# First full version of the two-layer SGU / pool / PEER forward pass, with hand-placed semaphores and overlaid SBUF scopes

A Trainium2 kernel in raw Bass, reviewed for correctness before it was run.

## The reference

~~~python
import jax, jax.numpy as jnp
from jax import lax
import numpy as np
D_MODEL = 1024
BATCH = 1
SEQ = 256
DEPTH = 2
GRID_W = 64
CTX_LEN = 256
N_MIXERS = 3
MOD_CHUNKS = 6
NORM_EPS = 1e-6
SGU_CHUNK = 128
SGU_WIDTH = 2 * D_MODEL
SGU_GROUPS = 8
SGU_GROUP_DIM = SGU_WIDTH // SGU_GROUPS
POOL_WINDOWS = (2, 4, 8, 16)
POOL_WIDTH = D_MODEL
POOL_GROUPS = len(POOL_WINDOWS)
POOL_GROUP_DIM = POOL_WIDTH // POOL_GROUPS
HEAD_DIM = 128
N_Q_HEADS = D_MODEL // HEAD_DIM
N_KV_HEADS = 2
Q_PER_KV = N_Q_HEADS // N_KV_HEADS
AXIS_DIM = HEAD_DIM // 2
ROPE_THETA = 10000.0
ATTN_BLOCK = 128
PEER_HEADS = 8
PEER_KEYS = 128
PEER_EXPERTS = PEER_KEYS * PEER_KEYS
PEER_TOPK = 16
PEER_QDIM = 256
PEER_HALF = PEER_QDIM // 2
PEER_CHUNK = 128
kernel_name = 'hybrid_diffusion_sgu_pool_gqa_peer'
def _rmsnorm(x, gain):
    xf = x.astype(jnp.float32)
    y = xf * lax.rsqrt(jnp.mean(xf * xf, axis=-1, keepdims=True) + NORM_EPS)
    return (y * gain.astype(jnp.float32)).astype(x.dtype)
def _modulate(x, gain, shift, scale):
    return _rmsnorm(x, gain) * (1 + scale) + shift
def _gelu(x):
    return jax.nn.gelu(x, approximate=False)
def _sgu_mixer(h, w_in, v_gain, w_s, b_s, w_out):
    bsz, length, _ = h.shape
    z = _gelu(h @ w_in)
    u, v = z[..., :SGU_WIDTH], z[..., SGU_WIDTH:]
    v = _rmsnorm(v, v_gain).reshape(bsz, length // SGU_CHUNK, SGU_CHUNK, SGU_GROUPS, SGU_GROUP_DIM)
    sv = jnp.einsum('gpq,bnqgd->bnpgd', w_s, v) + b_s.T[:, :, None]
    return (u * sv.reshape(bsz, length, SGU_WIDTH)) @ w_out
def _pool_mixer(h, w_in, w_grp, scale, w_out):
    bsz, length, _ = h.shape
    z = (h @ w_in).astype(jnp.float32).reshape(bsz, length, POOL_GROUPS, POOL_GROUP_DIM)
    cs = jnp.concatenate([jnp.zeros_like(z[:, :1]), jnp.cumsum(z, axis=1)], axis=1)
    t = jnp.arange(length)[:, None]
    half = jnp.array(POOL_WINDOWS, dtype=jnp.int32)[None, :] // 2
    lo = jnp.clip(t - half, 0, length)
    hi = jnp.clip(t + half, 0, length)
    gidx = jnp.arange(POOL_GROUPS)[None, :]
    cnt = (hi - lo).astype(jnp.float32)[None, :, :, None]
    pooled = (cs[:, hi, gidx] - cs[:, lo, gidx]) / cnt - z
    y = jnp.einsum('blgc,gcd->blgd', pooled, w_grp.astype(jnp.float32)).reshape(bsz, length, POOL_WIDTH)
    y = (y * scale.astype(jnp.float32)).astype(h.dtype)
    return y @ w_out
def _axial_rope_tables(length):
    rows = length // GRID_W
    r, col = jnp.meshgrid(jnp.arange(rows), jnp.arange(GRID_W), indexing='ij')
    pos = jnp.stack([r.reshape(-1), col.reshape(-1)], axis=-1).astype(jnp.float32)
    freqs = ROPE_THETA ** (-jnp.arange(0, AXIS_DIM, 2, dtype=jnp.float32) / AXIS_DIM)
    ang = pos[:, :, None] * freqs
    return jnp.cos(ang), jnp.sin(ang)
def _apply_axial_rope(x, cos, sin):
    xf = x.astype(jnp.float32).reshape(*x.shape[:-1], 2, AXIS_DIM)
    x1, x2 = xf[..., :AXIS_DIM // 2], xf[..., AXIS_DIM // 2:]
    c = cos[None, :, None]
    s = sin[None, :, None]
    out = jnp.concatenate([x1 * c - x2 * s, x2 * c + x1 * s], axis=-1)
    return out.reshape(x.shape).astype(x.dtype)
def _attend(q, k, v):
    s = jnp.einsum('bqhgd,bkhd->bhgqk', q, k).astype(jnp.float32) * (HEAD_DIM ** -0.5)
    p = jax.nn.softmax(s, axis=-1).astype(v.dtype)
    return jnp.einsum('bhgqk,bkhd->bqhgd', p, v)
def _attn_mixer(h_lat, h_ctx, w_qkv, q_gain, k_gain, w_o, need_ctx):
    def project(h):
        b, l, _ = h.shape
        qkv = h @ w_qkv
        nq, nk = N_Q_HEADS * HEAD_DIM, N_KV_HEADS * HEAD_DIM
        q = _rmsnorm(qkv[..., :nq].reshape(b, l, N_Q_HEADS, HEAD_DIM), q_gain)
        k = _rmsnorm(qkv[..., nq:nq + nk].reshape(b, l, N_KV_HEADS, HEAD_DIM), k_gain)
        v = qkv[..., nq + nk:].reshape(b, l, N_KV_HEADS, HEAD_DIM)
        return q, k, v
    bsz, length, _ = h_lat.shape
    ctx_len = h_ctx.shape[1]
    q_lat, k_lat, v_lat = project(h_lat)
    q_ctx, k_ctx, v_ctx = project(h_ctx)
    cos, sin = _axial_rope_tables(length)
    q_lat = _apply_axial_rope(q_lat, cos, sin).reshape(bsz, length, N_KV_HEADS, Q_PER_KV, HEAD_DIM)
    k_lat = _apply_axial_rope(k_lat, cos, sin)
    keys = jnp.concatenate([k_lat, k_ctx], axis=1)
    vals = jnp.concatenate([v_lat, v_ctx], axis=1)
    qb = q_lat.reshape(bsz, length // ATTN_BLOCK, ATTN_BLOCK, N_KV_HEADS, Q_PER_KV, HEAD_DIM).swapaxes(0, 1)
    o = lax.map(lambda blk: _attend(blk, keys, vals), qb)
    y_lat = o.swapaxes(0, 1).reshape(bsz, length, N_Q_HEADS * HEAD_DIM) @ w_o
    y_ctx = None
    if need_ctx:
        qc = q_ctx.reshape(bsz, ctx_len, N_KV_HEADS, Q_PER_KV, HEAD_DIM)
        y_ctx = _attend(qc, k_ctx, v_ctx).reshape(bsz, ctx_len, N_Q_HEADS * HEAD_DIM) @ w_o
    return y_lat, y_ctx
def _peer(h, w_q, k1, k2, u_tab, v_tab):
    n_tok = h.shape[0]
    q = (h @ w_q).reshape(n_tok, PEER_HEADS, PEER_QDIM)
    s1 = jnp.einsum('thd,hnd->thn', q[..., :PEER_HALF], k1).astype(jnp.float32)
    s2 = jnp.einsum('thd,hnd->thn', q[..., PEER_HALF:], k2).astype(jnp.float32)
    v1, i1 = lax.top_k(s1, PEER_TOPK)
    v2, i2 = lax.top_k(s2, PEER_TOPK)
    cand = (v1[..., :, None] + v2[..., None, :]).reshape(n_tok, PEER_HEADS, PEER_TOPK * PEER_TOPK)
    cidx = (i1[..., :, None] * PEER_KEYS + i2[..., None, :]).reshape(n_tok, PEER_HEADS, PEER_TOPK * PEER_TOPK)
    best, pos = lax.top_k(cand, PEER_TOPK)
    eidx = jnp.take_along_axis(cidx, pos, axis=-1)
    gate = jax.nn.softmax(best, axis=-1).astype(h.dtype)
    def block(args):
        hc, ic, gc = args
        act = jnp.einsum('chkd,cd->chk', jnp.take(u_tab, ic, axis=0), hc)
        return jnp.einsum('chk,chkd->cd', _gelu(act) * gc, jnp.take(v_tab, ic, axis=0))
    nb = n_tok // PEER_CHUNK
    out = lax.map(block, (h.reshape(nb, PEER_CHUNK, -1),
                          eidx.reshape(nb, PEER_CHUNK, PEER_HEADS, PEER_TOPK),
                          gate.reshape(nb, PEER_CHUNK, PEER_HEADS, PEER_TOPK)))
    return out.reshape(n_tok, -1)
def setup_inputs(seed: int = 0) -> dict:
    key = jax.random.key(seed)
    ks = iter(jax.random.split(key, 32))
    def nrm(shape, scale):
        return jax.random.normal(next(ks), shape, jnp.float32) * scale
    d = D_MODEL
    n_sgu = len(range(0, DEPTH, N_MIXERS))
    n_pool = len(range(1, DEPTH, N_MIXERS))
    n_attn = len(range(2, DEPTH, N_MIXERS))
    qkv_w = (N_Q_HEADS + 2 * N_KV_HEADS) * HEAD_DIM
    return {
        'x': nrm((BATCH, SEQ, d), 1.0),
        'c': nrm((BATCH, d), 1.0),
        'ctx': nrm((BATCH, CTX_LEN, d), 1.0),
        'c_ctx': nrm((d,), 1.0),
        'ada_w': nrm((DEPTH, d, MOD_CHUNKS * d), 0.5 * d ** -0.5),
        'ada_b': nrm((DEPTH, MOD_CHUNKS * d), 0.02),
        'norm1_g': 1.0 + nrm((DEPTH, d), 0.05),
        'norm2_g': 1.0 + nrm((DEPTH, d), 0.05),
        'sgu_w_in': nrm((n_sgu, d, 2 * SGU_WIDTH), d ** -0.5),
        'sgu_v_gain': 1.0 + nrm((n_sgu, SGU_WIDTH), 0.05),
        'sgu_w_s': nrm((n_sgu, SGU_GROUPS, SGU_CHUNK, SGU_CHUNK), SGU_CHUNK ** -0.5),
        'sgu_b_s': 1.0 + nrm((n_sgu, SGU_GROUPS, SGU_CHUNK), 0.05),
        'sgu_w_out': nrm((n_sgu, SGU_WIDTH, d), SGU_WIDTH ** -0.5),
        'pool_w_in': nrm((n_pool, d, POOL_WIDTH), d ** -0.5),
        'pool_w_grp': nrm((n_pool, POOL_GROUPS, POOL_GROUP_DIM, POOL_GROUP_DIM), POOL_GROUP_DIM ** -0.5),
        'pool_scale': 1.0 + nrm((n_pool, POOL_WIDTH), 0.05),
        'pool_w_out': nrm((n_pool, POOL_WIDTH, d), POOL_WIDTH ** -0.5),
        'attn_w_qkv': nrm((n_attn, d, qkv_w), d ** -0.5),
        'attn_q_gain': 1.0 + nrm((n_attn, HEAD_DIM), 0.05),
        'attn_k_gain': 1.0 + nrm((n_attn, HEAD_DIM), 0.05),
        'attn_w_o': nrm((n_attn, N_Q_HEADS * HEAD_DIM, d), (N_Q_HEADS * HEAD_DIM) ** -0.5),
        'peer_w_q': nrm((DEPTH, d, PEER_HEADS * PEER_QDIM), d ** -0.5),
        'peer_k1': nrm((DEPTH, PEER_HEADS, PEER_KEYS, PEER_HALF), PEER_HALF ** -0.5),
        'peer_k2': nrm((DEPTH, PEER_HEADS, PEER_KEYS, PEER_HALF), PEER_HALF ** -0.5),
        'peer_u': nrm((DEPTH, PEER_EXPERTS, d), d ** -0.5),
        'peer_v': nrm((DEPTH, PEER_EXPERTS, d), PEER_HEADS ** -0.5),
        'final_gain': 1.0 + nrm((d,), 0.05),
    }
def reference(x, c, ctx, c_ctx, ada_w, ada_b, norm1_g, norm2_g, sgu_w_in, sgu_v_gain, sgu_w_s, sgu_b_s,
              sgu_w_out, pool_w_in, pool_w_grp, pool_scale, pool_w_out, attn_w_qkv, attn_q_gain, attn_k_gain,
              attn_w_o, peer_w_q, peer_k1, peer_k2, peer_u, peer_v, final_gain):
    bsz, seq, d = x.shape
    ctx_len = ctx.shape[1]
    x_lat, x_ctx = x, ctx
    for i in range(DEPTH):
        kind, j = i % N_MIXERS, i // N_MIXERS
        need_ctx = i < DEPTH - 1
        mod_lat = jnp.split((jax.nn.silu(c) @ ada_w[i] + ada_b[i])[:, None, :], MOD_CHUNKS, axis=-1)
        mod_ctx = jnp.split((jax.nn.silu(c_ctx) @ ada_w[i] + ada_b[i])[None, None, :], MOD_CHUNKS, axis=-1)
        h_lat = _modulate(x_lat, norm1_g[i], mod_lat[0], mod_lat[1])
        h_ctx = _modulate(x_ctx, norm1_g[i], mod_ctx[0], mod_ctx[1]) if (need_ctx or kind == 2) else None
        y_ctx = None
        if kind == 0:
            y_lat = _sgu_mixer(h_lat, sgu_w_in[j], sgu_v_gain[j], sgu_w_s[j], sgu_b_s[j], sgu_w_out[j])
            if need_ctx:
                y_ctx = _sgu_mixer(h_ctx, sgu_w_in[j], sgu_v_gain[j], sgu_w_s[j], sgu_b_s[j], sgu_w_out[j])
        elif kind == 1:
            y_lat = _pool_mixer(h_lat, pool_w_in[j], pool_w_grp[j], pool_scale[j], pool_w_out[j])
            if need_ctx:
                y_ctx = _pool_mixer(h_ctx, pool_w_in[j], pool_w_grp[j], pool_scale[j], pool_w_out[j])
        else:
            y_lat, y_ctx = _attn_mixer(h_lat, h_ctx, attn_w_qkv[j], attn_q_gain[j], attn_k_gain[j],
                                       attn_w_o[j], need_ctx)
        x_lat = x_lat + mod_lat[2] * y_lat
        if need_ctx:
            x_ctx = x_ctx + mod_ctx[2] * y_ctx
        f_lat_in = _modulate(x_lat, norm2_g[i], mod_lat[3], mod_lat[4]).reshape(bsz * seq, d)
        if need_ctx:
            f_ctx_in = _modulate(x_ctx, norm2_g[i], mod_ctx[3], mod_ctx[4]).reshape(bsz * ctx_len, d)
            f = _peer(jnp.concatenate([f_lat_in, f_ctx_in], axis=0), peer_w_q[i], peer_k1[i], peer_k2[i],
                      peer_u[i], peer_v[i])
            f_lat = f[:bsz * seq]
            x_ctx = x_ctx + mod_ctx[5] * f[bsz * seq:].reshape(bsz, ctx_len, d)
        else:
            f_lat = _peer(f_lat_in, peer_w_q[i], peer_k1[i], peer_k2[i], peer_u[i], peer_v[i])
        x_lat = x_lat + mod_lat[5] * f_lat.reshape(bsz, seq, d)
    return _rmsnorm(x_lat, final_gain)
_drawn_inputs = setup_inputs
def setup_inputs(seed=0):
    import zlib
    import numpy as np
    out = dict(_drawn_inputs(seed))
    spreads = {}
    factors = {'norm2_g': 2.966, 'sgu_v_gain': 4.01, 'sgu_b_s': 4.168, 'pool_scale': 4.04}
    for name, (base, spread) in spreads.items():
        noise = np.random.default_rng([zlib.crc32(name.encode()), seed]).standard_normal(out[name].shape)
        drawn = base * np.exp(spread * noise) if base else spread * noise
        out[name] = __import__('jax').numpy.asarray(drawn.astype(out[name].dtype))
    for name, factor in factors.items():
        out[name] = (out[name] * factor).astype(out[name].dtype)
    return out
~~~

## The kernel

A first version; none has passed the check yet.

The kernel runs the latent path of both layers on one core with the token axis in the free dimension. All large weights except ada stream through four raw slots, and each is split into a high and a low float32r half, so that three fast matmuls stand in for one fp32 product. PEER is computed densely: gelu of all 16384 expert activations goes into `R`, one-hot matmuls build a gate grid per token that multiplies `R`, and the product is contracted with the streamed value table. SBUF is shared between the mixer, top-k, expert and output phases by opening and closing allocation scopes.

~~~python
from contextlib import ExitStack
import concourse.bass as bass
import numpy as np
from concourse import mybir
P = 128
D = 1024
KT = D // P
T = 256
TT = T // P
LAYERS = 2
CHUNKS = 6
EPS = 1e-6
SGU_W = 2048
SGU_FT = SGU_W // P
SGU_G = 8
HEADS = 8
KEYS = 128
TOPK = 16
HK = HEADS * TOPK
PG = 4
PAD = 8
EXP_TILES = KEYS
RAW = 4
BANKS = 4
HALF = 512
GRP = 4
NGRP = T // GRP
STREAM = [("w_in", 0, 32), ("w_out", 0, 16), ("w_q", 0, 16), ("u", 0, EXP_TILES), ("v", 0, EXP_TILES),
          ("p_in", 1, 8), ("p_out", 1, 8), ("w_q", 1, 16), ("u", 1, EXP_TILES), ("v", 1, EXP_TILES)]
BASE = {}
TOTAL = 0
for _name, _layer, _tiles in STREAM:
    BASE[_name, _layer] = TOTAL
    TOTAL += _tiles
def build(nc, xt_d, c_d, ada_d, adab_d, n1_d, n2_d, fg_d, w_in_d, vg_d, ws_d, bs_d, w_out_d, p_in_d, p_grp_d,
          ps_d, p_out_d, w_q_d, k1_d, k2_d, u_d, v_d, out_d):
    fp32, f32r, u32 = mybir.dt.float32, mybir.dt.float32r, mybir.dt.uint32
    ALU, ACT, AX = mybir.AluOpType, mybir.ActivationFunctionType, mybir.AxisListType
    ds = bass.ds
    stream_dram = {("w_in", 0): w_in_d, ("w_out", 0): w_out_d, ("p_in", 1): p_in_d, ("p_out", 1): p_out_d}
    for layer in range(LAYERS):
        stream_dram["w_q", layer] = w_q_d[layer]
        stream_dram["u", layer] = u_d[layer]
        stream_dram["v", layer] = v_d[layer]
    ctx = ExitStack()
    with ctx:
        def sb(name, shape, dt=fp32, at=None):
            return (at or ctx).enter_context(nc.sbuf_tensor(name, shape, dt))
        def sem(name):
            return ctx.enter_context(nc.semaphore(name))
        XT = sb("XT", [P, KT, T])
        hH = sb("hH", [P, KT, T], f32r)
        hL = sb("hL", [P, KT, T], f32r)
        raw = [sb(f"raw{s}", [P, KT * P]) for s in range(RAW)]
        wH = [sb(f"wH{s}", [P, HALF], f32r) for s in range(4)]
        wL = [sb(f"wL{s}", [P, HALF], f32r) for s in range(4)]
        gateH = [sb(f"gateH{s}", [P, T], f32r) for s in range(2)]
        gateL = [sb(f"gateL{s}", [P, T], f32r) for s in range(2)]
        mod = sb("mod", [P, LAYERS * CHUNKS * KT])
        adab = sb("adab", [P, LAYERS * CHUNKS * KT])
        n1 = sb("n1", [P, LAYERS * KT])
        n2 = sb("n2", [P, LAYERS * KT])
        fg = sb("fg", [P, KT])
        vg = sb("vg", [P, SGU_FT])
        ps = sb("ps", [P, KT])
        csT = sb("csT", [P, KT])
        gs = sb("gs", [P, 5, KT])
        eps = sb("eps", [P, 1])
        mean_w = sb("mean_w", [P, P])
        ident = sb("ident", [P, P])
        iota = sb("iota", [P, KEYS])
        iota_k = sb("iota_k", [P, TOPK])
        rstd = sb("rstd", [P, T])
        std = sb("std", [P, T])
        tick = sb("tick", [P, 4])
        ssq = sb("ssq", [P, 2])
        sel = sb("sel", [P, 3, TT, HK])
        selT = sb("selT", [P, 3, T])
        with ExitStack() as mix:
            UV = sb("UV", [P, 32, T], at=mix)
            vtok = sb("vtok", [P, TT, SGU_W], at=mix)
            gH = sb("gH", [P, SGU_FT, T], f32r, at=mix)
            gL = sb("gL", [P, SGU_FT, T], f32r, at=mix)
            sq = sb("sq", [P, KT, T], at=mix)
            hf = sb("hf", [P, KT, T], at=mix)
            bs = sb("bs", [P, SGU_G, P], at=mix)
            ws = sb("ws", [P, SGU_G, P], at=mix)
            keys = sb("keys", [P, 2, HEADS, KEYS], at=mix)
            Z = sb("Z", [P, KT, PAD + T + PAD], at=mix)
        with ExitStack() as tk:
            sb("under_topk", [P, 80 * T], at=tk)
            S = sb("S", [P, TT, 2 * HEADS, KEYS], at=tk)
            C = sb("C", [P, HEADS, TOPK * TOPK], at=tk)
            M = sb("M", [P, HK // 2, TOPK], at=tk)
            top_v = sb("top_v", [P, TT, 2 * HEADS, TOPK], at=tk)
            top_i = sb("top_i", [P, TT, 2 * HEADS, TOPK], u32, at=tk)
            top_f = sb("top_f", [P, TT, 2 * HEADS, TOPK], at=tk)
            best = sb("best", [P, TT, HEADS, TOPK], at=tk)
            pos = sb("pos", [P, TT, HEADS, TOPK], u32, at=tk)
            pos_ab = sb("pos_ab", [P, 2, TT, HK], u32, at=tk)
            ab = sb("ab", [P, 2, TT, HK], at=tk)
            ex = sb("ex", [P, TT, HEADS, TOPK], at=tk)
            zsum = sb("zsum", [P, TT * HEADS], at=tk)
        with ExitStack() as rr:
            R = sb("R", [P, EXP_TILES, T], at=rr)
        with ExitStack() as oo:
            otok = sb("otok", [P, TT, D], at=oo)
        oneA = [sb(f"oneA{s}", [P, GRP, KEYS]) for s in range(2)]
        oneB = [sb(f"oneB{s}", [P, GRP, KEYS]) for s in range(2)]
        ring = [ctx.enter_context(nc.psum_tensor(f"ring{b}", [P, 512], fp32)) for b in range(BANKS)]
        O = [ctx.enter_context(nc.psum_tensor(f"O{b}", [P, 512], fp32)) for b in range(4)]
        s_small = sem("s_small")
        s_const = sem("s_const")
        s_silu = sem("s_silu")
        s_ada = [sem(f"s_ada{s}") for s in range(8)]
        s_ada_used = sem("s_ada_used")
        s_mod = sem("s_mod")
        s_raw = [sem(f"s_raw{s}") for s in range(RAW)]
        s_h = sem("s_h")
        s_l = sem("s_l")
        s_pe = sem("s_pe")
        s_bank_a = sem("s_bank_a")
        s_bank_v = sem("s_bank_v")
        s_sq = sem("s_sq")
        s_ms = sem("s_ms")
        s_std = sem("s_std")
        s_hf = sem("s_hf")
        s_hH = sem("s_hH")
        s_hin = sem("s_hin")
        s_x = sem("s_x")
        s_vt = sem("s_vt")
        s_vc = sem("s_vc")
        s_ssq = sem("s_ssq")
        s_vn = sem("s_vn")
        s_mixed = sem("s_mixed")
        s_sv = sem("s_sv")
        s_gf = sem("s_gf")
        s_gH = sem("s_gH")
        s_gL = sem("s_gL")
        s_sc = sem("s_sc")
        s_scc = sem("s_scc")
        s_diff = sem("s_diff")
        s_exp = sem("s_exp")
        s_sel = sem("s_sel")
        s_selT = sem("s_selT")
        s_selc = sem("s_selc")
        s_one = sem("s_one")
        s_grid = sem("s_grid")
        s_gated = sem("s_gated")
        s_gH2 = sem("s_gH2")
        s_gL2 = sem("s_gL2")
        s_oc = sem("s_oc")
        s_ot = sem("s_ot")
        s_pg = sem("s_pg")
        s_pooled = sem("s_pooled")
        s_late = sem("s_late")
        s_vstep = sem("s_vstep")
        s_out = sem("s_out")
        block = ctx.enter_context(nc.Block())
        def modcol(layer, chunk, j=0, n=KT):
            at = (layer * CHUNKS + chunk) * KT + j
            return mod[:, at:at + n]
        small_loads = [(XT[:, :, :], xt_d), (csT[:, :], c_d), (adab[:, :], adab_d), (n1[:, :], n1_d),
                       (n2[:, :], n2_d), (fg[:, :], fg_d), (vg[:, :], vg_d), (ps[:, :], ps_d),
                       (bs[:, :, :], bs_d), (ws[:, :, :], ws_d), (keys[:, 0], k1_d[0]), (keys[:, 1], k2_d[0])]
        SMALL = 16 * len(small_loads)
        NORMS = 2 * LAYERS + 1
        ADA_TILES = LAYERS * CHUNKS * KT
        @block.sync
        def _(sp):
            for dst, src in small_loads:
                sp.dma_start(dst, src).then_inc(s_small, 16)
            for s in range(8):
                sp.dma_start(UV[:, 4 * s:4 * s + 4, :], ada_d[s]).then_inc(s_ada[s], 16)
            with sp.Fori(1, ADA_TILES // 8) as i:
                for s in range(8):
                    sp.wait_ge(s_ada_used, 8 * i + (s - 7))
                    sp.dma_start(UV[:, 4 * s:4 * s + 4, :], ada_d[ds(8 * i + s, 1)]).then_inc(s_ada[s], 16)
            for name, layer, tiles in STREAM:
                src = stream_dram[name, layer]
                base = BASE[name, layer]
                first = 0
                if base == 0:
                    for s in range(RAW):
                        sp.dma_start(raw[s][:, :], src[s]).then_inc(s_raw[s], 16)
                    first = 1
                with sp.Fori(first, tiles // RAW) as i:
                    for s in range(RAW):
                        sp.wait_ge(s_l, 8 * i + (2 * (base + s) - 6))
                        sp.dma_start(raw[s][:, :], src[ds(4 * i + s, 1)]).then_inc(s_raw[s], 16)
            sp.wait_ge(s_hf, NORMS)
            sp.dma_start(out_d, hf[:, :, :]).then_inc(s_out, 16)
            sp.wait_ge(s_out, 16)
        @block.gpsimd
        def _(pool):
            pool.memset(ident[:, :], 0.0).then_inc(s_const, 1)
            pool.memset(mean_w[:, :], 1.0 / D).then_inc(s_const, 1)
            pool.memset(eps[:, :], EPS).then_inc(s_const, 1)
            pool.iota(iota[:, :], [[1, KEYS]], base=0, channel_multiplier=0,
                      allow_small_or_imprecise_dtypes=True).then_inc(s_const, 1)
            pool.iota(iota_k[:, :], [[1, TOPK]], base=0, channel_multiplier=0,
                      allow_small_or_imprecise_dtypes=True).then_inc(s_const, 1)
            pool.wait_ge(s_const, 5)
            pool.affine_select(out=ident[:, :], in_=ident[:, :], compare_op=ALU.not_equal, fill=1.0, base=0,
                               pattern=[[-1, P]], channel_multiplier=1).then_inc(s_const, 1)
            pool.wait_ge(s_x, 2)
            pool.dma_start(keys[:, 0], k1_d[1]).then_inc(s_late, 16)
            pool.dma_start(keys[:, 1], k2_d[1]).then_inc(s_late, 16)
            pool.dma_start(UV[:, 0:8, :], p_grp_d).then_inc(s_late, 16)
        @block.scalar
        def _(act):
            def split_high(base, i, s, steps=(0, 1)):
                for half in steps:
                    q = 8 * i + (2 * (base + s) + half)
                    if half == 0:
                        act.wait_ge(s_raw[s % RAW], 16 * i + (base + s) // 4 * 16 + 16)
                    if not (isinstance(q, int) and q < 4):
                        act.wait_ge(s_pe, q - 3)
                    nc.scalar.activation(wH[(2 * s + half) % 4][:, :], raw[s % RAW][:, half * HALF:half * HALF + HALF],
                                         ACT.Copy).then_inc(s_h, 1)
            def ahead(base, i, s, end=False):
                if not end:
                    split_high(base, i, s + 2)
            def norm(n):
                act.wait_ge(s_x, n) if n else act.wait_ge(s_small, SMALL)
                nc.scalar.activation(sq[:, :, :], XT[:, :, :], ACT.Square).then_inc(s_sq, 1)
                act.wait_ge(s_ms, n + 1)
                nc.scalar.activation(std[:, :], O[0][:, 0:T], ACT.Sqrt, bias=eps[:, :]).then_inc(s_std, 1)
                if n < NORMS - 1:
                    act.wait_ge(s_hf, n + 1)
                    nc.scalar.activation(hH[:, :, :], hf[:, :, :], ACT.Copy).then_inc(s_hH, 1)
            act.wait_ge(s_small, SMALL)
            act.wait_ge(s_const, 6)
            nc.scalar.activation(csT[:, :], csT[:, :], ACT.Silu).then_inc(s_silu, 1)
            split_high(0, 0, 0)
            split_high(0, 0, 1)
            norm(0)
            for layer in range(LAYERS):
                if layer == 0:
                    with act.Fori(0, 32 // 4) as i:
                        for s in range(4):
                            ahead(BASE["w_in", 0], i, s)
                            nc.scalar.activation(UV[:, ds(4 * i + s, 1), :], ring[s][:, 0:T], ACT.Gelu)\
                                .then_inc(s_bank_a, 1)
                    for blk in range(8):
                        c, f = blk // 4, blk % 4
                        act.wait_ge(s_vt, blk + 1)
                        src = ring[blk] if blk < 4 else O[blk - 4]
                        nc.scalar.activation(vtok[:, c, f * 512:f * 512 + 512], src[:, :], ACT.Copy).then_inc(s_vc, 1)
                    for c in range(TT):
                        act.wait_ge(s_vc, 4 * c + 4)
                        nc.scalar.activation(sq[:, :, :].rearrange("p a b -> p (a b)"), vtok[:, c, :], ACT.Square,
                                             accum_out=ssq[:, c:c + 1]).then_inc(s_ssq, 1)
                        act.wait_ge(s_ssq, c + 1)
                    nc.scalar.activation(std[:, 0:2], ssq[:, :], ACT.Sqrt, bias=eps[:, :], scale=1.0 / SGU_W)\
                        .then_inc(s_ssq, 1)
                    for f in range(SGU_FT):
                        act.wait_ge(s_gf, f + 1)
                        nc.scalar.activation(gH[:, f, :], UV[:, SGU_FT + f, :], ACT.Copy).then_inc(s_gH, 1)
                    with act.Fori(0, 16 // 4) as i:
                        for s in range(4):
                            ahead(BASE["w_out", 0], i, s)
                else:
                    with act.Fori(0, 8 // 4) as i:
                        for s in range(4):
                            ahead(BASE["p_in", 1], i, s)
                    for f in range(KT):
                        act.wait_ge(s_gf, SGU_FT + f + 1)
                        nc.scalar.activation(gH[:, f, :], UV[:, 24 + f, :], ACT.Copy).then_inc(s_gH, 1)
                    with act.Fori(0, 8 // 4) as i:
                        for s in range(4):
                            ahead(BASE["p_out", 1], i, s)
                norm(2 * layer + 1)
                with act.Fori(0, 16 // 4) as i:
                    for s in range(4):
                        ahead(BASE["w_q", layer], i, s)
                        nc.scalar.activation(UV[:, ds(4 * i + s, 1), :], ring[s][:, 0:T], ACT.Copy)\
                            .then_inc(s_bank_a, 1)
                def experts(lo, hi):
                    with act.Fori(lo // 4, hi // 4) as i:
                        for s in range(4):
                            ahead(BASE["u", layer], i, s)
                            nc.scalar.activation(R[:, ds(4 * i + s, 1), :], ring[s][:, 0:T], ACT.Gelu)\
                                .then_inc(s_bank_a, 1)
                experts(0, 64)
                act.wait_ge(s_diff, layer + 1)
                nc.scalar.activation(best[:, :, :, :], ex[:, :, :, :], ACT.Exp).then_inc(s_exp, 1)
                experts(64, 80)
                act.wait_ge(s_sel, layer + 1)
                experts(80, 128)
                act.wait_ge(s_gated, 4 + (layer + 1) * NGRP)
                def split_gated(i, s):
                    nc.scalar.activation(gateH[s % 2][:, :], R[:, ds(4 * i + s, 1), :].rearrange("p a t -> p (a t)"),
                                         ACT.Copy).then_inc(s_gH2, 1)
                split_gated(0, 0)
                with act.Fori(0, 31) as i:
                    for s in range(4):
                        split_gated(i, s + 1)
                        ahead(BASE["v", layer], i, s)
                for s in range(4):
                    if s < 3:
                        split_gated(31, s + 1)
                    ahead(BASE["v", layer], 31, s, end=(layer == LAYERS - 1 and s >= 2))
                act.wait_ge(s_pe, 2 * (BASE["v", layer] + 128))
                for b in range(2):
                    nc.scalar.activation(otok[:, 0, 512 * b:512 * b + 512], O[b][:, :], ACT.Copy).then_inc(s_oc, 1)
                norm(2 * layer + 2)
        @block.vector
        def _(dve):
            steps = [0]
            def step(ins):
                steps[0] += 1
                ins.then_inc(s_vstep, 1)
                return steps[0]
            def after(n):
                dve.wait_ge(s_vstep, n)
            def split_low(base, i, s):
                for half in range(2):
                    dve.wait_ge(s_h, 8 * i + (2 * (base + s) + half + 1))
                    nc.vector.tensor_tensor(wL[(2 * s + half) % 4][:, :],
                                            raw[s % RAW][:, half * HALF:half * HALF + HALF],
                                            wH[(2 * s + half) % 4][:, :].bitcast(fp32), ALU.subtract).then_inc(s_l, 1)
            def ahead(base, i, s, end=False):
                if not end:
                    split_low(base, i, s + 2)
            def norm(n):
                dve.wait_ge(s_std, n + 1)
                after(step(nc.vector.reciprocal(rstd[:, :], std[:, :])))
                after(step(nc.vector.tensor_tensor(sq[:, :, :], XT[:, :, :],
                                                   rstd[:, None, :].to_broadcast([P, KT, T]), ALU.mult)))
                for k in range(KT):
                    if n == NORMS - 1:
                        last = nc.vector.tensor_scalar(hf[:, k, :], sq[:, k, :], fg[:, k:k + 1], None, ALU.mult)
                    else:
                        last = nc.vector.tensor_scalar(hf[:, k, :], sq[:, k, :], gs[:, n, k:k + 1],
                                                       modcol(n // 2, 3 * (n % 2), k, 1), ALU.mult, ALU.add)
                last.then_inc(s_hf, 1)
                if n < NORMS - 1:
                    dve.wait_ge(s_hH, n + 1)
                    nc.vector.tensor_tensor(hL[:, :, :], hf[:, :, :], hH[:, :, :].bitcast(fp32), ALU.subtract)\
                        .then_inc(s_hin, 1)
            def residual(layer, chunk, j, bank, half):
                return nc.vector.scalar_tensor_tensor(XT[:, j, :], bank[:, half * T:half * T + T],
                                                      modcol(layer, chunk, j, 1), XT[:, j, :], ALU.mult, ALU.add)
            nc.vector.memset(tick[:, 1:2], 0.0).then_inc(s_bank_v, 4)
            nc.vector.memset(tick[:, 2:3], 0.0).then_inc(s_bank_a, 4)
            nc.vector.memset(tick[:, 3:4], 0.0).then_inc(s_gated, 4)
            split_low(0, 0, 0)
            split_low(0, 0, 1)
            dve.wait_ge(s_small, SMALL)
            dve.wait_ge(s_ada_used, ADA_TILES)
            after(step(nc.vector.tensor_tensor(mod[:, :], O[1][:, 0:ADA_TILES], adab[:, :], ALU.add)))
            for layer in range(LAYERS):
                for m, gain in ((0, n1), (1, n2)):
                    n = 2 * layer + m
                    last = step(nc.vector.scalar_tensor_tensor(gs[:, n, :], modcol(layer, 3 * m + 1), 1.0,
                                                               gain[:, layer * KT:layer * KT + KT], ALU.add, ALU.mult))
            after(last)
            norm(0)
            for layer in range(LAYERS):
                if layer == 0:
                    with dve.Fori(0, 32 // 4) as i:
                        for s in range(4):
                            ahead(BASE["w_in", 0], i, s)
                    dve.wait_ge(s_ssq, 3)
                    after(step(nc.vector.reciprocal(rstd[:, 0:2], std[:, 0:2])))
                    for c in range(TT):
                        last = nc.vector.tensor_scalar(vtok[:, c, :], vtok[:, c, :], rstd[:, c:c + 1], None, ALU.mult)
                        last.then_inc(s_vn, 1)
                    for f in range(SGU_FT):
                        dve.wait_ge(s_mixed, f + 1)
                        g = f // (SGU_FT // SGU_G)
                        view = hf[:, f % 8, :].rearrange("p (c t) -> p c t", c=TT)
                        nc.vector.scalar_tensor_tensor(
                            view, ring[f % 4][:, 0:T].rearrange("p (c t) -> p c t", c=TT), vg[:, f:f + 1],
                            bs[:, g:g + 1, :].to_broadcast([P, TT, P]), ALU.mult, ALU.add).then_inc(s_sv, 1)
                        dve.wait_ge(s_sv, f + 1)
                        nc.vector.tensor_tensor(UV[:, SGU_FT + f, :], hf[:, f % 8, :], UV[:, f, :], ALU.mult)\
                            .then_inc(s_gf, 1)
                        if f:
                            dve.wait_ge(s_gH, f)
                            nc.vector.tensor_tensor(gL[:, f - 1, :], UV[:, SGU_FT + f - 1, :],
                                                    gH[:, f - 1, :].bitcast(fp32), ALU.subtract).then_inc(s_gL, 1)
                    dve.wait_ge(s_gH, SGU_FT)
                    nc.vector.tensor_tensor(gL[:, SGU_FT - 1, :], UV[:, 2 * SGU_FT - 1, :],
                                            gH[:, SGU_FT - 1, :].bitcast(fp32), ALU.subtract).then_inc(s_gL, 1)
                    base = BASE["w_out", 0]
                    for j in range(KT):
                        for s in range(2):
                            ahead(base, j // 2, 2 * (j % 2) + s)
                        dve.wait_ge(s_pe, 2 * (base + 2 * j + 2))
                        residual(0, 2, j, ring[j % 4], 0).then_inc(s_bank_v, 1)
                    dve.wait_ge(s_bank_v, 4 + 8)
                    nc.vector.memset(tick[:, 0:1], 0.0).then_inc(s_x, 1)
                else:
                    place = UV[:, 12, :]
                    hi_t, lo_t = UV[:, 13, :], UV[:, 14, :]
                    dve.wait_ge(s_const, 6)
                    last = step(nc.vector.tensor_scalar(UV[:, 12, 0:P], iota[:, :], 0.0, None, ALU.add))
                    last = step(nc.vector.tensor_scalar(UV[:, 12, P:T], iota[:, :], float(P), None, ALU.add))
                    last = step(nc.vector.memset(Z[:, :, 0:PAD], 0.0))
                    last = step(nc.vector.memset(Z[:, :, PAD + T:], 0.0))
                    after(last)
                    for g in range(PG):
                        half = float(1 << g)
                        last = step(nc.vector.tensor_scalar(hi_t, place, half, float(T), ALU.add, ALU.min))
                        last = step(nc.vector.tensor_scalar(lo_t, place, -half, 0.0, ALU.add, ALU.max))
                        after(last)
                        after(step(nc.vector.tensor_tensor(hi_t, hi_t, lo_t, ALU.subtract)))
                        after(step(nc.vector.reciprocal(UV[:, 8 + g, :], hi_t)))
                    base = BASE["p_in", 1]
                    for j in range(KT):
                        ahead(base, j // 4, j % 4)
                        dve.wait_ge(s_pe, 2 * (base + j + 1))
                        nc.vector.tensor_copy(Z[:, j, PAD:PAD + T], ring[j % 4][:, 0:T]).then_inc(s_bank_v, 1)
                    dve.wait_ge(s_bank_v, 4 + 16)
                    W = PAD + T + PAD
                    lev = [sq[:, :, :].rearrange("p a b -> p (a b)")[:, a * 2 * W:(a + 1) * 2 * W]
                           .rearrange("p (c w) -> p c w", c=2) for a in range(2)]
                    for g in range(PG):
                        z2 = Z[:, 2 * g:2 * g + 2, :]
                        after(step(nc.vector.tensor_tensor(lev[0][:, :, 1:W - 1], z2[:, :, 0:W - 2], z2[:, :, 1:W - 1],
                                                           ALU.add)))
                        lo, hi, cur = 1, W - 1, 0
                        for m in range(1, g + 1):
                            r = 1 << (m - 1)
                            lo, hi = lo + r, hi - r
                            after(step(nc.vector.tensor_tensor(lev[1 - cur][:, :, lo:hi], lev[cur][:, :, lo - r:hi - r],
                                                               lev[cur][:, :, lo + r:hi + r], ALU.add)))
                            cur = 1 - cur
                        pooled = vtok[:, 0, 2 * g * T:(2 * g + 2) * T].rearrange("p (c t) -> p c t", c=2)
                        after(step(nc.vector.tensor_tensor(pooled, lev[cur][:, :, PAD:PAD + T],
                                                           UV[:, 8 + g:9 + g, :].to_broadcast([P, 2, T]), ALU.mult)))
                        nc.vector.tensor_tensor(pooled, pooled, z2[:, :, PAD:PAD + T], ALU.subtract).then_inc(s_pooled, 1)
                    for f in range(KT):
                        dve.wait_ge(s_pg, f + 1)
                        src = (ring[f] if f < 4 else O[f - 4])[:, 0:T]
                        nc.vector.tensor_scalar(UV[:, 24 + f, :], src, ps[:, f:f + 1], None, ALU.mult).then_inc(s_gf, 1)
                        if f:
                            dve.wait_ge(s_gH, SGU_FT + f)
                            nc.vector.tensor_tensor(gL[:, f - 1, :], UV[:, 23 + f, :], gH[:, f - 1, :].bitcast(fp32),
                                                    ALU.subtract).then_inc(s_gL, 1)
                    dve.wait_ge(s_gH, SGU_FT + KT)
                    nc.vector.tensor_tensor(gL[:, KT - 1, :], UV[:, 31, :], gH[:, KT - 1, :].bitcast(fp32),
                                            ALU.subtract).then_inc(s_gL, 1)
                    base = BASE["p_out", 1]
                    for j in range(KT):
                        ahead(base, j // 4, j % 4)
                        dve.wait_ge(s_pe, 2 * (base + j + 1))
                        residual(1, 2, j, ring[j % 4], 0).then_inc(s_bank_v, 1)
                    dve.wait_ge(s_bank_v, 4 + 24)
                    nc.vector.memset(tick[:, 0:1], 0.0).then_inc(s_x, 1)
                norm(2 * layer + 1)
                with dve.Fori(0, 16 // 4) as i:
                    for s in range(4):
                        ahead(BASE["w_q", layer], i, s)
                for b in range(8):
                    dve.wait_ge(s_sc, 8 * layer + b + 1)
                    nc.vector.tensor_copy(S[:, b // 4, 4 * (b % 4):4 * (b % 4) + 4, :],
                                          (ring[b] if b < 4 else O[b - 4])[:, :].rearrange("p (a n) -> p a n", a=4))\
                        .then_inc(s_scc, 1)
                dve.wait_ge(s_scc, 8 * layer + 8)
                def top16(values, out_v, out_i):
                    after(step(nc.vector.max(out_v[:, 0:8], values)))
                    a = step(nc.vector.max_index(out_i[:, 0:8], out_v[:, 0:8], values))
                    after(a)
                    after(step(nc.vector.match_replace(values, out_v[:, 0:8], values, -3.0e38)))
                    after(step(nc.vector.max(out_v[:, 8:16], values)))
                    return step(nc.vector.max_index(out_i[:, 8:16], out_v[:, 8:16], values))
                def topk_step(n):
                    if n < 32:
                        tt, j = n // 16, n % 16
                        top16(S[:, tt, j, :], top_v[:, tt, j, :], top_i[:, tt, j, :])
                    elif n < 48:
                        tt, h = (n - 32) // 8, (n - 32) % 8
                        if h == 0:
                            after(steps[0])
                            v = top_v[:, tt, :, :].rearrange("p (h s) k -> p h s k", s=2)
                            after(step(nc.vector.tensor_tensor(
                                C[:, :, :].rearrange("p h (a b) -> p h a b", a=TOPK),
                                v[:, :, 0, :, None].to_broadcast([P, HEADS, TOPK, TOPK]),
                                v[:, :, 1, None, :].to_broadcast([P, HEADS, TOPK, TOPK]), ALU.add)))
                        top16(C[:, h, :], best[:, tt, h, :], pos[:, tt, h, :])
                    elif n == 48:
                        after(steps[0])
                        flat = pos[:, :, :, :].rearrange("p t h k -> p t (h k)")
                        step(nc.vector.tensor_scalar(pos_ab[:, 0], flat, 4, None, ALU.logical_shift_right))
                        step(nc.vector.tensor_scalar(pos_ab[:, 1], flat, 15, None, ALU.bitwise_and))
                        nc.vector.tensor_tensor(
                            ex[:, :, :, :].rearrange("p t h k -> p (t h) k"), best[:, :, :, :].rearrange("p t h k -> p (t h) k"),
                            best[:, :, :, 0:1].rearrange("p t h k -> p (t h) k").to_broadcast([P, TT * HEADS, TOPK]),
                            ALU.subtract).then_inc(s_diff, 1)
                        after(steps[0])
                    elif n == 49:
                        step(nc.vector.tensor_copy(ab[:, :, :, :], pos_ab[:, :, :, :]))
                        step(nc.vector.tensor_copy(top_f[:, :, :, :], top_i[:, :, :, :]))
                        after(steps[0])
                    elif n < 74:
                        tt, side, hh, what = (n - 50) // 12, (n - 50) // 6 % 2, (n - 50) // 3 % 2, (n - 50) % 3
                        half = HK // 2
                        if what == 0:
                            after(step(nc.vector.tensor_tensor(
                                M[:, :, :], ab[:, side, tt, hh * half:hh * half + half, None].to_broadcast([P, half, TOPK]),
                                iota_k[:, None, :].to_broadcast([P, half, TOPK]), ALU.is_equal)))
                        elif what == 1:
                            keys_of = top_f[:, tt, :, :].rearrange("p (h s) k -> p h s k", s=2)[:, 4 * hh:4 * hh + 4, side, None, :]
                            m4 = M[:, :, :].rearrange("p (h k) a -> p h k a", h=4)
                            after(step(nc.vector.tensor_tensor(m4, m4, keys_of.to_broadcast([P, 4, TOPK, TOPK]), ALU.mult)))
                        else:
                            after(step(nc.vector.tensor_reduce(sel[:, side, tt, hh * half:hh * half + half], M[:, :, :],
                                                               AX.X, ALU.add)))
                    elif n == 74:
                        dve.wait_ge(s_exp, layer + 1)
                        after(step(nc.vector.tensor_reduce(zsum[:, :], best[:, :, :, :].rearrange("p t h k -> p (t h) k"),
                                                           AX.X, ALU.add)))
                        after(step(nc.vector.reciprocal(zsum[:, :], zsum[:, :])))
                        nc.vector.tensor_tensor(
                            sel[:, 2, :, :].rearrange("p t (h k) -> p (t h) k", h=HEADS),
                            best[:, :, :, :].rearrange("p t h k -> p (t h) k"),
                            zsum[:, :, None].to_broadcast([P, TT * HEADS, TOPK]), ALU.mult).then_inc(s_sel, 1)
                base = BASE["u", layer]
                for n in range(76):
                    ahead(base, n // 4, n % 4)
                    topk_step(n)
                with dve.Fori(76 // 4, 128 // 4) as i:
                    for s in range(4):
                        ahead(base, i, s)
                dve.wait_ge(s_selT, layer + 1)
                for a in range(3):
                    step(nc.vector.tensor_copy(selT[:, a, :], O[a][:, 0:T]))
                after(steps[0])
                def one_hots(i, s):
                    for t in range(GRP):
                        tok = GRP * (4 * i + s) + t
                        nc.vector.tensor_scalar(oneA[s % 2][:, t, :], iota[:, :], selT[:, 0, ds(tok, 1)],
                                                selT[:, 2, ds(tok, 1)], ALU.is_equal, ALU.mult)
                        last = nc.vector.tensor_scalar(oneB[s % 2][:, t, :], iota[:, :], selT[:, 1, ds(tok, 1)], None,
                                                       ALU.is_equal)
                    last.then_inc(s_one, 1)
                def gate(i, s):
                    dve.wait_ge(s_grid, 4 * i + (layer * NGRP + s + 1))
                    r = R[:, :, ds(GRP * (4 * i + s), GRP)]
                    nc.vector.tensor_tensor(r, ring[s][:, :].rearrange("p (t n) -> p n t", t=GRP), r, ALU.mult)\
                        .then_inc(s_gated, 1)
                dve.wait_ge(s_bank_a, 4 + 32 + 144 * (layer + 1))
                with dve.Fori(0, NGRP // 4) as i:
                    for s in (0, 2):
                        one_hots(i, s)
                        one_hots(i, s + 1)
                        gate(i, s)
                        gate(i, s + 1)
                dve.wait_ge(s_gated, 4 + (layer + 1) * NGRP)
                def split_gated(i, s):
                    dve.wait_ge(s_gH2, 4 * i + (layer * EXP_TILES + s + 1))
                    nc.vector.tensor_tensor(gateL[s % 2][:, :], R[:, ds(4 * i + s, 1), :].rearrange("p a t -> p (a t)"),
                                            gateH[s % 2][:, :].bitcast(fp32), ALU.subtract).then_inc(s_gL2, 1)
                base = BASE["v", layer]
                split_gated(0, 0)
                with dve.Fori(0, 31) as i:
                    for s in range(4):
                        split_gated(i, s + 1)
                        ahead(base, i, s)
                for s in range(4):
                    if s < 3:
                        split_gated(31, s + 1)
                    ahead(base, 31, s, end=(layer == LAYERS - 1 and s >= 2))
                dve.wait_ge(s_pe, 2 * (base + 128))
                for b in range(2):
                    nc.vector.tensor_copy(otok[:, 1, 512 * b:512 * b + 512], O[2 + b][:, :]).then_inc(s_oc, 1)
                for j in range(KT):
                    if j % 2 == 0:
                        dve.wait_ge(s_ot, layer * 4 + j // 2 + 1)
                    step(residual(layer, 5, j, ring[j // 2], j % 2))
                after(steps[0])
                nc.vector.memset(tick[:, 0:1], 0.0).then_inc(s_x, 1)
                norm(2 * layer + 2)
        @block.tensor
        def _(pe):
            mm = nc.tensor.matmul
            def tile_product(base, i, s, bank, xH, xL, k0=0, first=True, last=True):
                for half in range(2):
                    pe.wait_ge(s_l, 8 * i + (2 * (base + s) + half + 1))
                    slot = (2 * s + half) % 4
                    for kk in range(4):
                        k = 4 * half + kk
                        a, b = wH[slot][:, kk * P:kk * P + P], wL[slot][:, kk * P:kk * P + P]
                        mm(bank[:, 0:T], a, xH[:, k0 + k, :], start=(first and k == 0), stop=False)
                        mm(bank[:, 0:T], a, xL[:, k0 + k, :], start=False, stop=False)
                        ins = mm(bank[:, 0:T], b, xH[:, k0 + k, :], start=False, stop=(last and k == KT - 1))
                    ins.then_inc(s_pe, 1)
            def stage(name, layer, emptied, before):
                base = BASE[name, layer]
                tiles = {"w_in": 32, "w_q": 16, "u": EXP_TILES, "p_in": 8, "p_out": 8}[name]
                xH, xL = (gH, gL) if name == "p_out" else (hH, hL)
                with pe.Fori(0, tiles // 4) as i:
                    for s in range(4):
                        pe.wait_ge(emptied, 4 * i + (before + s + 1))
                        tile_product(base, i, s, ring[s], xH, xL)
            def norm(n):
                pe.wait_ge(s_sq, n + 1)
                for k in range(KT):
                    ins = mm(O[0][:, 0:T], mean_w[:, :], sq[:, k, :], start=(k == 0), stop=(k == KT - 1))
                ins.then_inc(s_ms, 1)
            pe.wait_ge(s_silu, 1)
            pe.wait_ge(s_const, 6)
            with pe.Fori(0, ADA_TILES // 8) as i:
                for s in range(8):
                    pe.wait_ge(s_ada[s], 16 * i + 16)
                    w = UV[:, 4 * s:4 * s + 4, :].rearrange("p a b -> p (a b)")
                    for k in range(KT):
                        ins = mm(O[1][:, ds(8 * i + s, 1)], w[:, k * P:k * P + P], csT[:, k:k + 1],
                                 start=(k == 0), stop=(k == KT - 1))
                    ins.then_inc(s_ada_used, 1)
            norm(0)
            for layer in range(LAYERS):
                pe.wait_ge(s_hin, 2 * layer + 1)
                if layer == 0:
                    stage("w_in", 0, s_bank_a, 0)
                    pe.wait_ge(s_bank_a, 4 + 32)
                    for blk in range(8):
                        c, f = blk // 4, blk % 4
                        dst = ring[blk] if blk < 4 else O[blk - 4]
                        for q in range(4):
                            ins = nc.tensor.transpose(dst[:, q * P:q * P + P], UV[:, SGU_FT + 4 * f + q, c * P:c * P + P],
                                                      ident[:, :])
                        ins.then_inc(s_vt, 1)
                    pe.wait_ge(s_vn, TT)
                    for f in range(SGU_FT):
                        if f >= 4:
                            pe.wait_ge(s_sv, f - 3)
                        for c in range(TT):
                            ins = mm(ring[f % 4][:, c * P:c * P + P], vtok[:, c, f * P:f * P + P],
                                     ws[:, f // (SGU_FT // SGU_G), :], start=True, stop=True)
                        ins.then_inc(s_mixed, 1)
                    pe.wait_ge(s_gL, SGU_FT)
                    for j in range(KT):
                        pe.wait_ge(s_bank_v, j + 1)
                        for kk in range(2):
                            tile_product(BASE["w_out", 0], j // 2, 2 * (j % 2) + kk, ring[j % 4], gH, gL, KT * kk,
                                         first=(kk == 0), last=(kk == 1))
                else:
                    stage("p_in", 1, s_bank_v, 8)
                    pe.wait_ge(s_late, 48)
                    for f in range(KT):
                        g = f // 2
                        pe.wait_ge(s_pooled, g + 1)
                        dst = ring[f] if f < 4 else O[f - 4]
                        wg = UV[:, 0:8, :].rearrange("p a b -> p (a b)")
                        for kk in range(2):
                            at = (2 * f + kk) * P
                            ins = mm(dst[:, 0:T], wg[:, at:at + P],
                                     vtok[:, 0, (2 * g + kk) * T:(2 * g + kk + 1) * T], start=(kk == 0), stop=(kk == 1))
                        ins.then_inc(s_pg, 1)
                    pe.wait_ge(s_gL, SGU_FT + KT)
                    stage("p_out", 1, s_bank_v, 16)
                norm(2 * layer + 1)
                pe.wait_ge(s_hin, 2 * layer + 2)
                stage("w_q", layer, s_bank_a, 32 + 144 * layer)
                pe.wait_ge(s_bank_a, 4 + 48 + 144 * layer)
                for b in range(8):
                    tt, j0 = b // 4, 4 * (b % 4)
                    dst = ring[b] if b < 4 else O[b - 4]
                    for j in range(j0, j0 + 4):
                        ins = mm(dst[:, (j - j0) * P:(j - j0 + 1) * P], UV[:, j, tt * P:tt * P + P],
                                 keys[:, j % 2, j // 2, :], start=True, stop=True)
                    ins.then_inc(s_sc, 1)
                pe.wait_ge(s_scc, 8 * layer + 8)
                stage("u", layer, s_bank_a, 48 + 144 * layer)
                pe.wait_ge(s_sel, layer + 1)
                for a in range(3):
                    for tt in range(TT):
                        ins = nc.tensor.transpose(O[a][:, tt * P:tt * P + P], sel[:, a, tt, :], ident[:, :])
                ins.then_inc(s_selT, 1)
                pe.wait_ge(s_bank_a, 4 + 32 + 144 * (layer + 1))
                with pe.Fori(0, NGRP // 4) as i:
                    for s in range(4):
                        pe.wait_ge(s_one, 4 * i + (layer * NGRP + s + 1))
                        pe.wait_ge(s_gated, 4 * i + (layer * NGRP + s + 1))
                        for t in range(GRP):
                            ins = mm(ring[s][:, t * KEYS:(t + 1) * KEYS], oneB[s % 2][:, t, :], oneA[s % 2][:, t, :],
                                     start=True, stop=True)
                        ins.then_inc(s_grid, 1)
                base = BASE["v", layer]
                def values(i, s, first=False, last=False):
                    pe.wait_ge(s_gL2, 4 * i + (layer * EXP_TILES + s + 1))
                    for half in range(2):
                        pe.wait_ge(s_l, 8 * i + (2 * (base + s) + half + 1))
                        slot = (2 * s + half) % 4
                        for tt in range(TT):
                            o = O[2 * tt + half]
                            a = gateH[s % 2][:, tt * P:tt * P + P]
                            b = gateL[s % 2][:, tt * P:tt * P + P]
                            mm(o[:, :], a, wH[slot][:, :], start=first, stop=False)
                            mm(o[:, :], a, wL[slot][:, :], start=False, stop=False)
                            ins = mm(o[:, :], b, wH[slot][:, :], start=False, stop=last)
                        ins.then_inc(s_pe, 1)
                for s in range(4):
                    values(0, s, first=(s == 0))
                with pe.Fori(1, 31) as i:
                    for s in range(4):
                        values(i, s)
                for s in range(4):
                    values(31, s, last=(s == 3))
                pe.wait_ge(s_oc, 4 * (layer + 1))
                for j in range(KT):
                    for tt in range(TT):
                        ins = nc.tensor.transpose(ring[j // 2][:, (j % 2) * T + tt * P:(j % 2) * T + tt * P + P],
                                                  otok[:, tt, j * P:j * P + P], ident[:, :])
                    if j % 2:
                        ins.then_inc(s_ot, 1)
                norm(2 * layer + 2)
def tiles_of(w, n_in):
    n = w.shape[-1]
    w = w.reshape(n_in, KT, P, n // P, P).transpose(3, 0, 2, 1, 4)
    return np.ascontiguousarray(w.reshape(n // P * n_in, P, KT * P))
def kernel(**inputs):
    import concourse.bacc as bacc
    from concourse.bass_utils import run_bass_kernel_spmd
    a = {k: np.asarray(v) for k, v in inputs.items()}
    def cols(w):
        return np.ascontiguousarray(w.reshape(-1, P).T)
    arrays = {
        "xt": np.ascontiguousarray(a["x"][0].reshape(T, KT, P).transpose(2, 1, 0)),
        "c": cols(a["c"]),
        "ada": np.concatenate([tiles_of(a["ada_w"][i], 1) for i in range(LAYERS)]),
        "adab": cols(a["ada_b"]),
        "n1": cols(a["norm1_g"]),
        "n2": cols(a["norm2_g"]),
        "fg": cols(a["final_gain"]),
        "w_in": tiles_of(a["sgu_w_in"][0], 1),
        "vg": cols(a["sgu_v_gain"]),
        "ws": np.ascontiguousarray(a["sgu_w_s"][0].transpose(2, 0, 1)),
        "bs": np.ascontiguousarray(np.broadcast_to(a["sgu_b_s"][0], (P, SGU_G, P))),
        "w_out": tiles_of(a["sgu_w_out"][0], 2),
        "p_in": tiles_of(a["pool_w_in"][0], 1),
        "p_grp": np.ascontiguousarray(
            a["pool_w_grp"][0].reshape(PG, 2, P, 2, P).transpose(2, 0, 3, 1, 4).reshape(P, 8, T)),
        "ps": cols(a["pool_scale"]),
        "p_out": tiles_of(a["pool_w_out"][0], 1),
        "w_q": np.stack([tiles_of(a["peer_w_q"][i], 1) for i in range(LAYERS)]),
        "k1": np.ascontiguousarray(a["peer_k1"].transpose(0, 3, 1, 2)),
        "k2": np.ascontiguousarray(a["peer_k2"].transpose(0, 3, 1, 2)),
        "u": np.ascontiguousarray(a["peer_u"].reshape(LAYERS, EXP_TILES, P, KT, P).transpose(0, 1, 4, 3, 2)
                                  .reshape(LAYERS, EXP_TILES, P, KT * P)),
        "v": a["peer_v"].reshape(LAYERS, EXP_TILES, P, D),
    }
    nc = bacc.Bacc("TRN2", target_bir_lowering=False, num_devices=1)
    args = [nc.dram_tensor(f"in_{k}", v.shape, mybir.dt.from_np(v.dtype), kind="ExternalInput").ap()
            for k, v in arrays.items()]
    out = nc.dram_tensor("out_t", (P, KT, T), mybir.dt.float32, kind="ExternalOutput").ap()
    build(nc, *args, out)
    r = run_bass_kernel_spmd(nc, [{f"in_{k}": v for k, v in arrays.items()}], core_ids=[0])
    return r.results[0]["out_t"].transpose(2, 1, 0).reshape(1, T, D)
~~~

## The check

The check is the build for the chip, then a run in the instruction-level simulator with its race detector on. The run must end, and the outputs must be finite and agree with the reference within bounds. The ways it can end:

A. it passes
B. a data race: two accesses to the same memory (SBUF, PSUM or DRAM) that nothing orders, a PSUM bank conflict among them
C. a semaphore race: a wait that different increments can meet, or an increment or clear that is not ordered with a wait and can change what the wait sees
D. deadlock or hang: instructions wait on each other for ever, whether the build finds the cycle, the simulator stops, or the run times out
E. NaN or inf turns up in an output or on the way
F. wrong values: finite, but they differ from the reference by more than the check allows
G. a read of memory that was never written or still holds another tile's data, or an access out of bounds
H. the build refuses the kernel: no space, an operand or instruction that the hardware rules do not allow, or a check of the builder such as low-precision accumulation
I. the chip stops the program with an error

## The review, before the run

**Weight stream.** Tile n has halves q=2n and 2n+1.
- ACT waits `s_pe >= q-3` before writing `wH`, so PE has finished q-4. DVE waits on `s_h`, so `wL` inherits that order.
- SP waits `s_l >= 2n-6`, which means tile n-4 has been split.
- Every BASE is a multiple of 4, so the slot numbers hold.
- The second half in `ahead` waits for `2*(n+1)`. This is also what makes ACT's read of `ring[s]` safe.

**Bank counts.**
- `s_bank_a` is 4+32+16+128 after layer 0 and gains 144 in layer 1. The `before` values 0, 32, 48, 176 and 192 fit.
- `s_bank_v` reaches 12, 20 and 28, as its waits ask.
- `s_oc` takes two increments from each of two engines, and its wait needs all of them.

**Ada, norms, SGU, pool.**
- The ada ring waits for n-7 uses, which is right.
- `O[0]` and `O[1]` are read before PE returns to them.
- Same-engine DVE dependences go through waits such as `after`, `s_sv` or `s_hH`.
- Pool windows end at exactly `PAD..PAD+T`. The layouts of `ws`, `p_grp`, `w_out` and the keys agree with the reference.

**Top-k against experts.** The top-k state starts 80 KiB above the scope base. ACT writes `R[0:80]` first, and waits for `s_sel` before `R[80:]`. DVE posts `s_diff` at step 48 and needs `s_exp` at step 74, while ACT waits at tiles 64 and 80. There is no cycle.

**Values.** `gateH[m%2]` is rewritten only after the previous `ahead` saw tile m-2 finish, and `gateL` follows it. `otok` is written after the last `s_pe`. The transposes wait on `s_oc`.

**Space.** Permanent tensors through `selT` total about 72,544 bytes per partition. `R` adds 131,072, giving 203,616, which fits in the roughly 208 KiB that the Trainium skill's "SBUF — State Buffer" page calls usable.

**Least trusted: where `oneA` and `oneB` land.** `mix`, `tk`, `rr` and `oo` are opened and closed in turn, so each starts at the same base. That is the purpose of the scheme. `oneA = [sb(f"oneA{s}", [P, GRP, KEYS]) ...]` comes after all four have closed, so it starts at that base too, under `R`.
- Each one-hot buffer is 4·128·4 = 2 KiB, and one `R` tile is 1 KiB.
- So `oneA[0]` is `R[:, 0:2]`, `oneA[1]` is `R[:, 2:4]`, `oneB[0]` is `R[:, 4:6]` and `oneB[1]` is `R[:, 6:8]`.

`R` is live at that point. DVE has just waited for `s_bank_a` to confirm that all 128 tiles are written, and `gate` then reads and writes `R[:, :, ds(GRP * (4 * i + s), GRP)]` across every tile.

First trip, i=0:
1. DVE writes groups 0 and 1 by `one_hots(i, s)` and `one_hots(i, s + 1)`.
2. `gate(0, 0)` waits only for `s_grid >= 1`, which is PE's group 0.
3. PE may still be reading `oneA[1]` and `oneB[1]` for group 1. The initial `s_gated` credit of 4 lets it run ahead.
4. `gate(0, 0)` writes `R[:, 2, 0:4]`, which is `oneA[1][:, 0, 0:4]`. Nothing orders that write against PE's read.

The same gate also reads bytes that DVE's own `one_hots(0, 1)` wrote, with no wait on that group's `s_one`. Even without the timing, expert tiles 0 to 7 would hold one-hots in place of gelu values, so the results would be wrong as well. The race detector should object first. Allocating the one-hots before the scopes would still fit: 80,736 + 131,072 = 211,808 bytes.

**Smaller doubts.** `activation` writes `[P, 1, T]` from `[P, T]`, DMAs move `[1, P, 1024]` into `[P, 1024]`, and a compute instruction increments a semaphore by 4. The builder might refuse any of these. Near-ties in top-k carry a small numeric risk.

Chances: A 9%, B 64%, C 2%, D 3%, E 2%, F 9%, G 4%, H 6%, I 1%.

Forecast: B

## The result

The version read memory that it had not written, or went out of bounds.

~~~text
RuntimeError: Attempt to read data for sbuf tensor R (id: 68) accessed memory that's potentially conflicting with
  - oneA0 (line 48, 
~~~

## The repair

A later version passed the same check. Against the failing version:

~~~diff
--- before.py
+++ after.py
@@ -76,6 +76,8 @@
         ssq = sb("ssq", [P, 2])
         sel = sb("sel", [P, 3, TT, HK])
         selT = sb("selT", [P, 3, T])
+        oneA = [sb(f"oneA{s}", [P, GRP, KEYS]) for s in range(2)]
+        oneB = [sb(f"oneB{s}", [P, GRP, KEYS]) for s in range(2)]
         with ExitStack() as mix:
             UV = sb("UV", [P, 32, T], at=mix)
             vtok = sb("vtok", [P, TT, SGU_W], at=mix)
@@ -105,8 +107,6 @@
             R = sb("R", [P, EXP_TILES, T], at=rr)
         with ExitStack() as oo:
             otok = sb("otok", [P, TT, D], at=oo)
-        oneA = [sb(f"oneA{s}", [P, GRP, KEYS]) for s in range(2)]
-        oneB = [sb(f"oneB{s}", [P, GRP, KEYS]) for s in range(2)]
         ring = [ctx.enter_context(nc.psum_tensor(f"ring{b}", [P, 512], fp32)) for b in range(BANKS)]
         O = [ctx.enter_context(nc.psum_tensor(f"O{b}", [P, 512], fp32)) for b in range(4)]
         s_small = sem("s_small")
~~~

## Which parts matter

Each of these was run through the same check:

- only the part of the repair at lines 79 to 79 (from `with ExitStack() as mix:`) of the failing version: was refused by the build ("ValueError: Tensor name 'oneA0' already used (TensorDebugInfo(tensor_name='oneA0', format='NHC', shape=VecI64([128, 4, 128]))) /   line 753, in kernel: build(nc, *args, out) /   line 110, in build: oneA = [sb(f"oneA{s}", [P, GRP, KEYS]) for s in range(2)]")

## Why

**The fault.** `oneA = [sb(f"oneA{s}", [P, GRP, KEYS]) for s in range(2)]` and the `oneB` line after it came after `with ExitStack() as rr:` and `with ExitStack() as oo:` had closed. Every scope from `mix` to `oo` opens and closes before the next, and each gives its space back. The scopes therefore all start at the same SBUF offset, just above `selT`. The one-hot buffers were allocated next, for the rest of the kernel, from that same offset. They lie under `R`, which stays in use after its scope has closed in Python.

**The arithmetic.** One tile of `R` is 256 fp32 per partition, or 1 KiB. One one-hot buffer is 4 × 128 fp32, or 2 KiB. `oneA0` is `R[:, 0:2]`, `oneA1` is `R[:, 2:4]`, `oneB0` is `R[:, 4:6]` and `oneB1` is `R[:, 6:8]`.

**How the message comes about.**
1. In layer 0 the vector engine waits with `dve.wait_ge(s_bank_a, 4 + 32 + 144 * (layer + 1))`, which is 180. ACT has then written all 128 tiles of `R`.
2. On the first trip, `one_hots(0, 0)` writes `oneA0` and `oneB0` over tiles 0, 1, 4 and 5. `one_hots(0, 1)` writes the other two buffers over tiles 2, 3, 6 and 7.
3. `gate(0, 0)` takes `r = R[:, :, ds(GRP * (4 * i + s), GRP)]`, tokens 0 to 3 of all 128 tiles, as an input. Its elements in tile 0 are `oneA0[:, 0, 0:4]`.
4. Those bytes now belong to `oneA0`, so the simulator refuses the read of `R`.

The part of the message shown does not name the instruction, but the code does. `R` is read only in `gate` and in the two `split_gated` functions. Both of those come after a wait for `s_gated` to reach `4 + (layer + 1) * NGRP`, so `gate(0, 0)` is the first read.

The overlap with `oneA0` needs no bad timing. `one_hots(0, 0)` raises `s_one`, PE waits for it and raises `s_grid`, and `gate(0, 0)` waits for that. The accesses are ordered; the bytes are simply the wrong tensor's.

**The repair.** It is one move in two hunks. The added pair of lines places the buffers before `mix` opens. They then sit below the common base, and no scope covers them. The deleted pair is the old allocation.

The run with only the addition was refused because the name `oneA0` was already in use. It shows that the old lines must go, and says nothing about memory. Deletion alone was not run; it would leave `oneA` and `oneB` undefined where the engine code uses them.

The whole move passes the check. It is a cure and does not merely silence the checker, because `R` keeps its gelu values and the one-hots have their own 8 KiB. Space allows it: 72,544 + 8,192 + 131,072 = 211,808 bytes, against about 208 KiB.

**Not settled.** The message is cut off after `oneA0`, so whether it also listed the other three buffers is not shown. Whether the race detector would have objected later, had the read been allowed, was not run.

## On a chip

By the code it would do harm on a chip, though no chip run is shown: the one-hots overwrite tiles 0 to 7 of `R`, so the gates for those 1024 experts multiply one-hot values in place of gelu values and the output is wrong. The write of `gate(0, 0)` can also change `oneA1` and `oneB1` while PE is still reading them, which adds a dependence on timing; the Trainium skill's "Trainium Architecture — The Big Picture" calls such unsynchronised access to the same memory a real hazard.

## The review in hindsight

The review found the cause exactly. It placed all four buffers on the right tiles of `R`, named `gate` as the victim, and proposed the move that later passed, with the byte count. It then chose another letter.

The step that went wrong is "The race detector should object first." It rested on the write of `gate(0, 0)` into `oneA1` while PE may still read it. That race can be argued from the code, but the same instruction first reads `R` as an input, and the read already touches `oneA0`.

Of the read by `gate(0, 0)`, the review named the bytes from `one_hots(0, 1)`, and again as a matter of missing order ("with no wait on that group's `s_one`"). It also saw that tiles 0 to 7 would hold one-hots "Even without the timing", but counted that as wrong results. The bytes of group 0 are read too, fully ordered through `s_one` and `s_grid`. A simulator that refuses reads of bytes owned by another tensor stops there whatever the timing. Asking which read is the first to reach the shared bytes under the wrong tensor's name would have pointed to G.

## What to carry to other kernels

When SBUF is shared by scopes that open and close in turn from one base, as here, what is allocated after the last scope closes is laid out upward from that same base. Compare its lifetime with that of every tensor in the closed scopes, and allocate buffers that must live alongside them before the first scope opens. When two live tensors share bytes, find the first read that finds the other tensor's data: here the simulator refused that read although semaphores ordered the two accesses.
